# A change to a kernel

A Trainium2 kernel in raw Bass. Each change is traced through the code before it is run; then its result is given, and at the end why.

## The inputs

From the reference program:

~~~python
D_MODEL = 1024
BATCH = 1
SEQ = 256
DEPTH = 2
CHUNK = 64
Q_BLOCK = 128
HEAD_DIM = 64
ROPE_DIM = HEAD_DIM // 4
ROPE_THETA = 500000.0
RMS_EPS = 1e-6
A_HEADS = D_MODEL // (2 * HEAD_DIM)
A_WIDTH = A_HEADS * HEAD_DIM
B_HEADS = D_MODEL // (4 * HEAD_DIM)
B_QK_WIDTH = B_HEADS * 2 * HEAD_DIM
B_VDIM = 2 * HEAD_DIM
B_WIDTH = B_HEADS * B_VDIM
C_WIDTH = D_MODEL // 2
CONV_W = 3
D_HEADS = D_MODEL // (2 * HEAD_DIM)
D_WIDTH = D_HEADS * HEAD_DIM
D_LEFT_CHUNKS = 8
D_BAND = (D_LEFT_CHUNKS + 1) * CHUNK
REL_CLIP = 128
X_HEADS = 4
X_HEAD_DIM = D_MODEL // X_HEADS
N_MEM = 256
D_FF = 2816
N_EVEN = (DEPTH + 1) // 2
N_ODD = DEPTH // 2
EVEN_SIZES = (A_WIDTH, A_WIDTH, A_WIDTH, A_HEADS, B_QK_WIDTH, B_QK_WIDTH, B_WIDTH)
ODD_SIZES = (C_WIDTH, C_WIDTH, C_WIDTH, D_WIDTH, D_WIDTH, D_WIDTH)
EVEN_IN = 3 * A_WIDTH + A_HEADS + 2 * B_QK_WIDTH + B_WIDTH
ODD_IN = 3 * C_WIDTH + 3 * D_WIDTH
EVEN_MIX = A_WIDTH + B_WIDTH
ODD_MIX = C_WIDTH + D_WIDTH
DEPTH_2 = 1
def setup_inputs(seed=0):
    out = dict(first_inputs(seed))
    for name, value in second_inputs(seed + 1).items():
        if name != "x":
            out[name + "_2"] = value
    return out
def setup_inputs(seed=0):
    import zlib
    import numpy as np
    out = dict(_drawn_inputs(seed))
    spreads = {}
    factors = {'odd_qk_gains': 8.0,
     'x_qk_gains': 5.368,
     'norm_mix_2': 8.0,
     'sinks_2': 40.457,
     'lam_re_2': 64.0,
     'lam_im_2': 52.568,
     'log_step_2': 60.296,
     'b_re_2': 64.0,
     'b_im_2': 64.0,
     'c_re_2': 64.0,
     'c_im_2': 64.0,
     'norm_ffn_2': 3.965,
     'norm_final_2': 7.986}
    for name, (base, spread) in spreads.items():
        noise = np.random.default_rng([zlib.crc32(name.encode()), seed]).standard_normal(out[name].shape)
        drawn = base * np.exp(spread * noise) if base else spread * noise
        out[name] = jnp.asarray(drawn.astype(out[name].dtype))
    for name, factor in factors.items():
        out[name] = (out[name] * factor).astype(out[name].dtype)
    return out
~~~

## The kernel

This version passes the check below. Parts that the changes do not touch are left out, as marked.

~~~python
import math
from contextlib import ExitStack
import numpy as np
import concourse.bass as bass
from concourse import mybir
F32 = mybir.dt.float32
F32R = mybir.dt.float32r
I32 = mybir.dt.int32
ALU = mybir.AluOpType
ACT = mybir.ActivationFunctionType
AX = mybir.AxisListType.X
P = 128
# ... lines 13 to 18 left out
SLOT = 1024
NRAW = 4
NSPLIT = 3
# ... lines 22 to 32 left out
CONST_N = 904 + 128
# ... lines 34 to 57 left out
    def take(self):
        out, self.free = self.free, []
        return out
    def put(self, *toks):
        self.free += toks
# ... lines 63 to 66 left out
    def next(self):
        b = self.bufs[self.n % len(self.bufs)]
        self.n += 1
        return b
class Queue:
    def __init__(self, eng, sem):
        self.eng, self.sem, self.count, self.seen = eng, sem, 0, {}
    def wait(self, toks):
# ... lines 75 to 84 left out
    def op(self, fn, after=(), inc=True):
        self.wait(after)
        ins = fn(self.eng)
        if not inc:
            return None
        self.count += 1
        ins.then_inc(self.sem, 1)
        return (self.sem, self.count)
    def last(self):
        return (self.sem, self.count) if self.count else None
# ... lines 95 to 97 left out
def build_in(nc, D, ctx, plan):
    def sb(name, shape, dt=F32):
        return ctx.enter_context(nc.sbuf_tensor(name, shape, dt))
    def newsem(name):
        return ctx.enter_context(nc.semaphore(name))
    pe = Queue(nc.tensor, newsem("s_pe"))
# ... lines 104 to 106 left out
    sp = Queue(nc.sync, newsem("s_sp"))
    dsem = {}
    def dma(q, out, in_, name, after=()):
        if name not in dsem:
            dsem[name] = [newsem("d_" + name), 0]
        d = dsem[name]
        d[1] += 16
        q.wait(after)
        q.eng.dma_start(out, in_).then_inc(d[0], 16)
        return (d[0], d[1])
    def snapshot():
        return [q.last() for q in (pe, act, dve, pool)]
    raw = [sb(f"raw{i}", [P, SLOT]) for i in range(NRAW)]
# ... lines 120 to 122 left out
    hT = [sb(f"hT{i}", [P, 8, 256], F32R) for i in range(2)]
# ... lines 124 to 126 left out
    S_rot = Rot([R1[:, 512 * i:512 * i + 512] for i in range(4)])
# ... lines 128 to 130 left out
    R2 = sb("R2", [P, 4096])
    xkT = R2[:, 0:2048].rearrange("p (k t) -> p k t", k=8)
    xv = R2[:, 2048:4096].rearrange("p (t n) -> p t n", t=2)
    vsb = sb("vsb", [P, 2, 512])
    O = sb("O", [P, 2, 1024])
    M = sb("M", [P, 2, 1024])
    cumT = M[0:8, 0, 512:1024].rearrange("p (a n) -> p a n", a=2)
    biasA = sb("biasA", [P, 8, 256])
    biasB = sb("biasB", [P, 8, 256])
    gates = [xkT.rearrange("p k t -> p (k t)").rearrange("p (t n) -> p t n", t=2), xv, O[:, :, :]]
    fs_rot = Rot([biasA[:, 2 * i:2 * i + 2, :].rearrange("p a b -> p (a b)") for i in range(4)])
    fa_rot = Rot([biasB[:, 2 * i:2 * i + 2, :].rearrange("p a b -> p (a b)") for i in range(4)])
    sqj_rot = Rot([sb(f"sqj{i}", [P, 512])[:, :] for i in range(2)])
    cst = sb("cst", [P, CONST_N])
    gcol = sb("gcol", [P, 112])
    rows = sb("rows", [112, P])
    st = sb("st", [P, 1700])
    evg = sb("evg", [P, 4, 64])
    odg = sb("odg", [P, 2, 64])
# ... lines 150 to 156 stand in the diff
    ssr = R1[0:16, 2304:2688].rearrange("p (a n) -> p a n", a=3)
    lsr = R1[0:16, 2688:2690]
    rope = sb("rope", [P, 2, 2, 8])
    rtmp_rot = Rot([sb(f"rtmp{i}", [P, 4, 8, 8])[:, :, :, :] for i in range(1)])
# ... lines 161 to 173 stand in the diff
    gcount = [0]
    tb = [banks[4], banks[5], banks[6]]
    tcount = [0]
# ... lines 177 to 183 stand in the diff
        assert stn[0] <= 1700, stn
        return st[:, stn[0] - n:stn[0]]
    ident = cst[:, 0:128]
    tri = cst[:, 128:256]
    ones = cst[:, 256:384]
    maskc = cst[:, 384:640]
    maskb = cst[:, 640:896]
    inv8 = cst[:, 896:904]
    flip = cst[:, 904:1032]
    def sel(h, n):
        return cst[0:8, h:h + 1].to_broadcast([8, n])
    def v(d):
# ... lines 196 to 202 stand in the diff
            dma(sp, rows[88:96, :], v("norm_ffn_2").rearrange("l (k p) -> (l k) p", p=P), "rows"),
            dma(sp, rows[96:108, :], v("odd_conv_w").rearrange("o w (k p) -> (o w k) p", p=P), "rows"),
            dma(sp, rows[108:112, :], v("d_skip_2").rearrange("l (k p) -> (l k) p", p=P), "rows")][-1]
    tsm = [dma(pool, evg[:, :, :].rearrange("p a b -> p (a b)"), bc_rows(v("even_qk_gains"), 256), "sm"),
# ... lines 207 to 213 stand in the diff
           dma(pool, ssr[:, 1, :], v("lam_im_2").rearrange("l (j a) p -> (l j) (a p)", a=2), "sm"),
           dma(pool, lsr[:, :], v("log_step_2").rearrange("l (j a) -> (l j) a", a=2), "sm")][-1]
    tz = pool.op(lambda e: e.memset(BL[:, :, :, :], 0.0))
    for ri, nm in enumerate(("b_re_2", "b_im_2")):
        src = v(nm).rearrange("l (j a) p h -> a p (l j) h", a=2)
        for a in range(2):
            tbl = dma(pool, BL[64 * a:64 * a + 64, ri, :, 16 * a:16 * a + 16], src[a], "bl", [tz])
# ... lines 221 to 225 left out
    def advance(upto):
        if plan is None:
            return
        while stage["split"] < min(upto + 1, len(plan)):
            j = stage["split"]
            while stage["loaded"] < min(j + NRAW, len(plan)):
                i = stage["loaded"]
                stage["loaded"] += 1
                name, l, k0, nk, pieces = plan[i]
# ... lines 235 to 252 left out
    def piece(name, l, k0, nk, pieces):
        j = stage["used"]
        stage["used"] += 1
        entry = (name, l, k0, nk, tuple(pieces))
        order.append(entry)
        if plan is not None:
            assert plan[j] == entry, (plan[j], entry)
        advance(j + NSPLIT - 1)
        n = nk * sum(w for _, w in pieces)
        hi, lo = (a[j % NSPLIT][:, 0:n].rearrange("p (k n) -> p k n", k=nk) for a in (whi, wlo))
        return hi, lo, splittok.get(j, []), j
    def release(j, tok):
        spfree[j % NSPLIT] = tok
    def per_piece(width):
        return SLOT // width
    def products(bank_ap, a, b, start, stop, after, inc, skip=False):
        (ah, al), (bh, bl) = a, b
        pe.op(lambda e: e.matmul(bank_ap, ah, bh, start=start, stop=False, skip_group_check=skip), after, inc=False)
        pe.op(lambda e: e.matmul(bank_ap, ah, bl, start=False, stop=False, skip_group_check=skip), inc=False)
        return pe.op(lambda e: e.matmul(bank_ap, al, bh, start=False, stop=stop, skip_group_check=skip), inc=inc)
# ... lines 273 to 278 stand in the diff
                return got
# ... lines 280 to 286 stand in the diff
            hi, lo, tok, j = piece(W[0], W[1], k0, nk, pieces)
            if k0 and middle:
                middle()
                middle = None
            for kk in range(nk):
                kt = k0 + kk
# ... lines 293 to 299 stand in the diff
            release(j, r)
# ... lines 301 to 307 stand in the diff
            nk = min(per_piece(width), KT - k0)
            hi, lo, tok, j = piece(W[0], W[1], k0, nk, pieces)
            for kk in range(nk):
                kt = k0 + kk
# ... lines 312 to 318 stand in the diff
                        done[m // 2] = r
            release(j, r)
        return pair, done
    def rsqrt(src, n, after):
        y, t = stat(n), stat(n)
        yi, ti = y.bitcast(I32), t.bitcast(I32)
        r = dve.op(lambda e: e.tensor_scalar(ti, src.bitcast(I32), 1, None, ALU.logical_shift_right), after)
        r = dve.op(lambda e: e.tensor_scalar(yi, ti, -1.0, 1597463007.0, ALU.mult, ALU.add), [r])
        for _ in range(3):
            r = dve.op(lambda e: e.tensor_tensor(t, y, y, ALU.mult), [r])
            r = dve.op(lambda e: e.scalar_tensor_tensor(out=t, in0=t, scalar=-0.5, in1=src, op0=ALU.mult,
                                                        op1=ALU.mult), [r])
            r = dve.op(lambda e: e.scalar_tensor_tensor(out=y, in0=t, scalar=1.5, in1=y, op0=ALU.add,
                                                        op1=ALU.mult), [r])
        return y, r
    def rstd(ss, n, count, after):
        ms = stat(n)
# ... lines 336 to 348 stand in the diff
            r = dve.op(lambda e: e.tensor_copy(hi, src), list(after) + list(free))
# ... lines 350 to 390 stand in the diff
        if pick == "act" or (pick is None and evac_n[0] % 2):
            return act.op(lambda e: e.activation(dst, src, ACT.Copy), after)
        return dve.op(lambda e: e.tensor_copy(dst, src), after)
    def add_x(bank, t, n0, scale, tok):
        r = dve.op(lambda e: e.scalar_tensor_tensor(out=x[:, t, n0:n0 + 512], in0=bank.ap[:, :], scalar=scale,
                                                    in1=x[:, t, n0:n0 + 512], op0=ALU.mult, op1=ALU.add), [tok])
        bank.put(r)
        return r
    def both(T, k0=0):
        return lambda kt, t: tuple(a[:, k0 + kt, t * P:(t + 1) * P] for a in T)
# ... lines 401 to 415 stand in the diff
        nch = F // (P * per)
        acc = banks[0:4]
        pair = (banks[4], banks[5])
        accfree = [b.take() for b in acc]
        aTfree = [oTb.take(), []]
        aTfree[1] = list(aTfree[0])
        tcnt = [0]
        made = {}
        def turn(c, toks, bufs):
            def go():
                out = []
                for g in range(per // 2):
                    b = banks[6 + tcnt[0] % 2]
                    tcnt[0] += 1
                    fb = b.take()
                    for i in range(2):
                        for t in range(2):
                            jj = 2 * g + i
# ... lines 434 to 436 left out
                    hi, lo = flat(oT, 4 * (c % 2) + 2 * g, 2)
# ... lines 438 to 462 left out
        fin = [None] * 4
        middle = None
        for c in range(nch):
            pcs = [(256 * c, 256), (F + 256 * c, 256)] if gated else [(512 * c, 512)]
            _, done = gemm(both(hT), 8, (names[0], l), pcs, hr, pair, middle)
            toks, bufs = [], []
            for t in range(2):
# ... lines 470 to 478 left out
                pair[t].put(r)
                s.put(r)
                toks.append(r)
                bufs.append(a)
# ... lines 483 to 496 stand in the diff
    pending = []
    late = []
    def finish_late():
        while late:
            f, into = late.pop(0)
# ... lines 502 to 519 left out
    def head_prep(bank, tok, nh, hd, gain, dst, k0, t, rope_on=False, dstfree=()):
# ... lines 521 to 523 left out
        ss = stat(nh)
# ... lines 525 to 527 left out
        r = dve.op(lambda e: e.tensor_tensor(n3, bank.ap[:, 0:w].rearrange("p (h d) -> p h d", h=nh),
                                             rs.unsqueeze(2).to_broadcast([P, nh, hd]), ALU.mult), [r])
        bank.put(r)
        r = pool.op(lambda e: e.tensor_tensor(n3, n3, gain.unsqueeze(1).to_broadcast([P, nh, hd]), ALU.mult),
                    [r, tsm])
        if rope_on:
            tmp = rtmp_rot.next()
            ft = tmp.take()
            q = tmp.ap
# ... lines 537 to 543 stand in the diff
            tmp.put(r)
        nt = w // P
        def finish():
            b = nextbank()
            fb = b.take()
            for i in range(nt):
                r2 = pe.op(lambda e, i=i: e.transpose(b.ap[:, i * P:(i + 1) * P], sq.ap[:, i * P:(i + 1) * P], ident),
                           [r, tgc] + fb, inc=(i == nt - 1))
            r3 = evac(dst[:, k0:k0 + nt, t * P:(t + 1) * P], b.ap[:, 0:nt * P].rearrange("p (k n) -> p k n", k=nt),
# ... lines 553 to 557 left out
    def softmax_group(s, nh, nk, tok, sink=None):
        s3 = s.ap[:, 0:nh * nk].rearrange("p (h k) -> p h k", h=nh)
        nm, sm = stat(nh), stat(nh)
# ... lines 561 to 578 left out
        fb = b.take()
# ... lines 580 to 662 left out
    def transpose_out(src_cols, k0, toks, oT_free):
        out = []
        for g in range(2):
# ... lines 666 to 673 left out
            hi, lo = flat(oT, k0 + 2 * g, 2)
# ... lines 675 to 679 left out
    tg = {}
    b0 = nextbank()
    r = pe.op(lambda e: e.transpose(b0.ap[:, 0:112], rows[:, :], cst[0:112, 0:112]), [tcst, trow])
    tgc = dve.op(lambda e: e.tensor_copy(gcol[:, :], b0.ap[:, 0:112]), [r])
    b0.put(tgc)
    def trig_prep():
        r = dve.op(lambda e: e.tensor_copy(posf[:, :], posr[:, :]), [tsm])
        r0 = dve.op(lambda e: e.tensor_copy(ssr[:, 2, :].rearrange("p (a n) -> p a n", a=2),
                                            lsr[:, :].unsqueeze(2).to_broadcast([16, 2, 64])), [tsm])
        b = nextbank()
        fb = b.take()
        pe.op(lambda e: e.transpose(b.ap[:, 0:2], posf[:, :], cst[0:2, 0:2]), [r, tcst] + fb, inc=False)
        for i in range(3):
            r = pe.op(lambda e, i=i: e.transpose(b.ap[:, 16 + 16 * i:32 + 16 * i], ssr[:, i, :], cst[0:16, 0:16]),
# ... lines 694 to 700 stand in the diff
        for t in range(2):
            r = dve.op(lambda e, t=t: e.tensor_scalar(ang[:, 8 * t:8 * t + 8], inv8, raw[:, t:t + 1], None, ALU.mult),
                       [r])
        r = dve.op(lambda e: e.tensor_tensor(ang[:, 16:32], li, SM[:, 0, :], ALU.mult), [r, rdt])
        k, kh, kl, pk = stat(32), stat(32), stat(32), pieces_of_two_pi()
        r = dve.op(lambda e: e.tensor_scalar(k, ang, 1.0 / TWO_PI, MAGIC, ALU.mult, ALU.add), [r])
        r = dve.op(lambda e: e.tensor_scalar(k, k, MAGIC, None, ALU.subtract), [r])
        r = dve.op(lambda e: e.tensor_scalar(kh, k, 1.0 / 2048, MAGIC, ALU.mult, ALU.add), [r])
        r = dve.op(lambda e: e.tensor_scalar(kh, kh, MAGIC, 2048.0, ALU.subtract, ALU.mult), [r])
        r = dve.op(lambda e: e.tensor_tensor(kl, k, kh, ALU.subtract), [r])
        for kk, pp in ((kh, pk[0]), (kl, pk[0]), (kh, pk[1]), (kl, pk[1]), (kh, pk[2]), (kl, pk[2]), (k, pk[3])):
# ... lines 712 to 715 left out
        na = stat(32)
        r2 = dve.op(lambda e: e.tensor_scalar(na, ang, -1.0, None, ALU.mult), [r])
        r2 = dve.op(lambda e: e.tensor_tensor(na, na, ang, ALU.min), [r2])
        r2 = dve.op(lambda e: e.tensor_scalar(na, na, math.pi / 2, None, ALU.add), [r2])
        sn, cs = stat(32), stat(32)
        r1 = act.op(lambda e: e.activation(sn, ang, ACT.Sin), [r])
        r2 = act.op(lambda e: e.activation(cs, na, ACT.Sin), [r2])
        r = dve.op(lambda e: e.tensor_copy(rope[:, 0, :, :].rearrange("p a b -> p (a b)"), cs[:, 0:16]), [r2])
        tro = dve.op(lambda e: e.tensor_copy(rope[:, 1, :, :].rearrange("p a b -> p (a b)"), sn[:, 0:16]), [r1])
# ... lines 725 to 728 left out
        rm = act.op(lambda e: e.activation(SM[:, 1, :], w[0], ACT.Exp), [r])
        def tt(o, a, b_, op, after):
            return dve.op(lambda e: e.tensor_tensor(o, a, b_, op), after)
# ... lines 732 to 734 left out
        tt(w[2], lr, lr, ALU.mult, [])
        r = tt(w[3], li, li, ALU.mult, [])
        r = tt(w[2], w[2], w[3], ALU.add, [r])
        rd = dve.op(lambda e: e.reciprocal(w[2], w[2]), [r])
        r = tt(w[3], w[0], lr, ALU.mult, [rd])
        r = tt(w[4], w[1], li, ALU.mult, [])
        r = tt(w[3], w[3], w[4], ALU.add, [r])
        r = tt(SM[:, 4, :], w[3], w[2], ALU.mult, [r])
        r = tt(w[4], w[1], lr, ALU.mult, [r])
# ... lines 744 to 758 stand in the diff
            for J in range(4):
                r2 = pe.op(lambda e, b=b, ri=ri, J=J: e.transpose(
                    b.ap[:, J * P:(J + 1) * P], BL[:, ri, 4 * J:4 * J + 4, :].rearrange("p j h -> p (j h)"), ident),
                    [r] + fb, inc=(J == 3))
            tbt = dve.op(lambda e, b=b, ri=ri: e.tensor_copy(BT[:, ri, :, :].rearrange("p J c -> p (J c)"), b.ap[:, :]),
# ... lines 764 to 771 stand in the diff
    def phase_table(J):
        t = pq0[J % 2]
        r = [pool.op(lambda e: e.tensor_copy(t[:, ri, :, 0:1], SM[:, 2 + ri, 4 * J:4 * J + 4].unsqueeze(2)),
                     [tg["sm"], spilled.get(J - 2)]) for ri in range(2)]
        n = 1
        while n < 256:
            c, s = t[:, 0, :, 0:n], t[:, 1, :, 0:n]
            cw = t[:, 0, :, n - 1:n].to_broadcast([P, 4, n])
            sw = t[:, 1, :, n - 1:n].to_broadcast([P, 4, n])
            u1, u2 = tabs[:, 0, :, 0:n], tabs[:, 1, :, 0:n]
            for out, (a, b_), op in ((0, (cw, sw), ALU.subtract), (1, (sw, cw), ALU.add)):
                ra = pool.op(lambda e: e.tensor_tensor(u1, c, a, ALU.mult), r)
# ... lines 784 to 787 left out
        spilled[J] = dma(pool, spill[J], early[J % 2].rearrange("p k t -> p (k t)"), f"spill{J}", [ro])
    def load_table(J):
        src = spill[J].rearrange("p (r n) -> p r n", r=2)
        dst = M[:, :, :] if J % 2 == 0 else kT.rearrange("p (r j) n -> p r (j n)", r=2)
        ptab[J] = dma(pool, dst, src, f"tab{J % 2}", pqb[J % 2].take() + [spilled[J]])
    def mem_load():
        fr = xnb.take()
# ... lines 795 to 801 stand in the diff
    def cross_kv_fillers(l):
        W = ("x_w_kv", l)
        xg_r = []
        out = {"k": [], "v": []}
        xkfree = xkv.take()
        txg = dma(pool, xg[:, :, :].rearrange("p a b -> p (a b)"), bc_rows(v("x_qk_gains")[l], 512), "xg", xgfree[:])
        def chunk(c):
            def start():
                pair, done = gemm(both(mT), 8, W, [(512 * c, 512)], mready[:])
# ... lines 811 to 826 left out
        fillers.extend([chunk(c) for c in range(4)])
        return out, KG
    xgfree = []
    def cross_attention(xready, l, kvout, KG):
        hr = norm_T(x, xready, (5 * l + 2) * 8, hTb)
# ... lines 832 to 842 left out
        ready = qr + kvout["k"]
# ... lines 844 to 880 left out
        outr = []
# ... lines 882 to 886 left out
        toks, pl = project_x(both(oT), 8, ("x_w_o", l), outr, 1.0)
        oTb.put(pl)
        return toks
    def even_mixer(xready):
        hr = norm_T(x, xready, 8, hTb)
        snap = snapshot() + R1free
        W = ("even_w_in", 0)
        lhs = both(hT)
        qr, vr = [], []
        def chunk_qk(c0, gi, dst, rope_on, acc, dfree):
            pair, done = gemm(lhs, 8, W, [(c0, 512)], hr)
# ... lines 898 to 929 stand in the diff
                per = 512 // nk
                for h0 in range(0, 8, per):
                    b = nextbank()
                    fb = b.take()
                    for i in range(per):
                        h = h0 + i
                        pe.op(lambda e, b=b, i=i, h=h, nk=nk: e.matmul(
                            b.ap[:, i * nk:(i + 1) * nk], sel(h, P), cumT[:, 1, 0:nk], start=True, stop=False),
                            [r1] + fb, inc=False)
# ... lines 939 to 953 left out
        pair, done = gemm(lhs, 8, W, [(1024, 512)], hr)
# ... lines 955 to 960 left out
        R = {}
# ... lines 962 to 991 left out
        outr = transpose_out(0, 0, ot, oTf)
# ... lines 993 to 1003 left out
        fin = []
# ... lines 1005 to 1069 left out
        toks, pl = project_x(both(oT), 8, ("even_w_out", 0), outr, 1.0)
# ... lines 1071 to 1073 left out
    vfree = Buf(None)
    mem_read = []
    def odd_mixer(xready):
        hr = norm_T(x, xready, (5 + 1) * 8, hTb)
        snap = snapshot()
        W = ("odd_w_in", 0)
        lhs = both(hT)
# ... lines 1081 to 1096 left out
        for n, (c0, dst) in enumerate(((1536, qT), (2048, kT))):
# ... lines 1098 to 1100 left out
        pair, done = gemm(lhs, 8, W, [(2560, 512)], hr)
# ... lines 1102 to 1109 left out
        R = {}
        uc = biasB
        def f_conv(which, c0):
            def start():
# ... lines 1114 to 1116 left out
                def consume():
# ... lines 1118 to 1143 left out
                    else:
                        R["o"] = []
                        for m in range(2):
# ... lines 1147 to 1150 left out
                            hi, lo = flat(oT, 2 * m, 2)
# ... lines 1152 to 1155 left out
        fillers.extend([f_conv("c", 512), f_conv("h", 1024), f_conv("b", 0)])
        kvout, KG = cross_kv_fillers(1)
        q_at = lambda h, t: qT[64 * (h % 2):64 * (h % 2) + 64, h // 2, t * P:(t + 1) * P]
        k_at = lambda h, nk: kT[64 * (h % 2):64 * (h % 2) + 64, h // 2, 0:nk]
        def bias_at(heads, t):
            return biasA[:, heads[0]:heads[-1] + 1:2, 256 - P * (t + 1):256], tbias
        ot = head_attention(q_at, k_at, lambda h, kt: vsb[:, kt, 64 * h:64 * h + 64], qr, vr, bias_at, snap, 512)
# ... lines 1163 to 1169 stand in the diff
    def second_mixer(xready):
        hr = norm_T(x, xready, 80, hTb)
        snap = snapshot()
        W = ("w_in_2", 0)
        lhs = both(hT)
        rhs = lambda kt: tuple(a[:, kt, :] for a in hT)
        tal = [dma(pool, (biasA, biasB)[i][:, :, :], v("alibi")[i], f"al{i}", snap) for i in range(2)]
        tzc = [pool.op(lambda e: e.memset(CL[ri], 0.0), snap) for ri in range(2)][-1]
        for ri, nm in enumerate(("c_re_2", "c_im_2")):
            src = v(nm).rearrange("l (J g) h p -> g h (l J) p", g=8)
# ... lines 1180 to 1220 left out
        pair, done = gemm_T(rhs, 8, W, [(768, 512)], hr)
# ... lines 1222 to 1245 left out
        slices.extend(f_gate(c) for c in range(4))
# ... lines 1247 to 1277 left out
        slices.extend(f_gate(c) for c in (4, 5))
# ... lines 1279 to 1289 left out
            for b in rot.bufs:
                b.put(*snap2)
        crbuf = [Buf(CR[:, i]) for i in range(2)]
        tcr = {}
        def project_of(J):
            buf = crbuf[J % 2]
            fc = buf.take()
            for ri in range(2):
                b = nextbank()
                r = pe.op(lambda e: e.transpose(b.ap[:, 0:P], CL[ri][:, J, :], ident), [tcl] + b.take())
                dst = bass.AP(buf.ap.tensor, buf.ap.offset + 512 * ri, [[2048, P], [160, 4], [1, 32]])
                r = dve.op(lambda e: e.tensor_scalar(dst, b.ap[:, 0:P].rearrange("p (j c) -> p j c", j=4),
                                                     -1.0 if ri else 1.0, None, ALU.mult), [r, tzr] + fc)
                b.put(r)
            tcr[J] = r
# ... lines 1305 to 1317 stand in the diff
            T1, T2 = T.ap[:, 0], T.ap[:, 1]
            dve.op(lambda e: e.tensor_tensor(T1, b3, c, ALU.mult), [r, ptab[J]] + T.take())
            r = dve.op(lambda e: e.tensor_tensor(T2, b3, s, ALU.mult))
            b.put(r)
            r1 = pool.op(lambda e: e.tensor_tensor(X.ap[:, 0, :], T1[:, 0, :], T2[:, 1, :], ALU.add), [r] + X.take())
            r2 = pool.op(lambda e: e.tensor_tensor(X.ap[:, 1, :], T1[:, 1, :], T2[:, 0, :], ALU.subtract), [r])
            return T, X, (r1, r2)
        def turn_forth(J, jj, T, X, rx):
            mg = SM[:, 1, 4 * J + jj:4 * J + jj + 1].to_broadcast([P, 256])
# ... lines 1327 to 1338 left out
            r1 = pool.op(lambda e: e.tensor_tensor(X.ap[:, 0, :], T1[:, 0, :], T2[:, 1, :], ALU.subtract), [r])
# ... lines 1340 to 1342 left out
        def project(J, jj, X, rh):
            fy = ob.take() if jj == 0 else []
            for ri in range(2):
                r = pe.op(lambda e: e.matmul(
                    ob.ap[:, 0:256], crbuf[J % 2].ap[:, ri, P * jj:P * jj + P], X.ap[:, ri, :],
                    start=(jj == 0 and ri == 0), stop=(jj == 3 and ri == 1)), rh + [tcr[J]] + fy, inc=(ri == 1))
            X.put(r)
            if jj < 3:
                return
            crbuf[J % 2].put(r)
            r = dve.op(lambda e: e.scalar_tensor_tensor(
                out=zin[:, J, :], in0=uT[:, J, :], scalar=gcol[:, 108 + J:109 + J], in1=ob.ap[:, 0:256], op0=ALU.mult,
                op1=ALU.add), [r] + snap2)
            ob.put(r)
            rz.append(r)
            if J + 2 < 4:
# ... lines 1359 to 1373 stand in the diff
        drain_fill()
        fh = hTb.take()
        for J in range(4):
            rz2[J] = halves(hT[0][:, J, :], hT[1][:, J, :], zin[:, J, :], [rz2[J]], fh)
        gated(both(oT), 4, ("w_o_swa_2", 0), outa, 0)
# ... lines 1379 to 1402 left out
        outr = []
        fo = oTb.take()
        for c in range(2):
            for g in range(2):
                b = nextbank()
                fb = b.take()
                for i in range(2):
                    for t in range(2):
                        col = 512 * c + (2 * g + i) * P
                        r = pe.op(lambda e, i=i, t=t, col=col, b=b: e.transpose(
                            b.ap[:, (2 * i + t) * P:(2 * i + t + 1) * P], M[:, t, col:col + P], ident),
                            [mtok[(c, t)]] + fb, inc=(i == 1 and t == 1))
                k0 = 4 * c + 2 * g
                hi, lo = flat(oT, k0, 2)
                r2 = halves(hi, lo, b.ap[:, :], [r], fo)
                b.put(r2)
                outr.append(r2)
        toks, pl = project_x(both(oT), 8, ("w_out_2", 0), outr, 1.0)
# ... lines 1421 to 1440 stand in the diff
    tok = ffn(tok, (5 + 4) * 8, 1, ("ffn2_w_in", "ffn2_w_out"), 2816, True, 0.5)
    tok = second_mixer(tok)
    tok = ffn(tok, 88, 0, ("w_ff1_2", "w_ff2_2"), 4096, False, 1.0)
    fsn = snapshot()
    tgf = dma(pool, M[:, 0, :], bc_rows(v("norm_final_2"), 1024), "gf", fsn)
    r, tr = row_rstd(x, tok)
    ends = []
# ... lines 1448 to 1454 stand in the diff
    return order
NAMES = ['x', 'mem', 'positions', 'ln_gains', 'ffn1_w_in', 'ffn1_w_out', 'ffn2_w_in', 'ffn2_w_out', 'even_w_in',
         'even_f_bias', 'even_qk_gains', 'even_lambda', 'even_subln_gain', 'even_w_out', 'odd_w_in', 'odd_conv_w',
         'odd_qk_gains', 'odd_rel_bias', 'odd_w_out', 'x_w_q', 'x_w_kv', 'x_qk_gains', 'x_w_o', 'norm_mix_2', 'w_in_2',
         'sinks_2', 'lam_re_2', 'lam_im_2', 'log_step_2', 'b_re_2', 'b_im_2', 'c_re_2', 'c_im_2', 'd_skip_2',
# ... lines 1460 to 1482 left out
    _, plan = program(None)
    nc, _ = program(plan)
    r = run(nc, [arrays], core_ids=[0])
    return np.asarray(r.results[0]["out"])
~~~

## The check

Each version is built for the chip and then run in the instruction-level simulator with its race detector on. The run must end, and the outputs must be finite and agree with the reference within bounds. A version can fail by a data race, a semaphore race, a deadlock, NaN or inf, wrong values, a read of memory that it has not written, or a refusal by the build. The simulator fills memory that was never written with NaN and refuses most reads of bytes that still belong to an earlier tile. The race detector takes semaphore waits and drains, with what follows from them, as order. Queue order serves between TensorE's matmuls and transposes, except in the row-tile case below; on another engine it does not order a compute instruction's write after an earlier compute instruction's read, whatever the distance. It also counts as data races, when nothing orders them, two engines on one PSUM bank and 32-partition quadrant, reads included; two matmuls from different row tiles of one tiling mode into one bank and quadrant; and two Pool instructions in which different Q7 cores both read or both write the same 16 partitions, the cores being counted from each operand's start partition. A wait on an engine's compute instruction covers its earlier compute instructions. Most reads of SBUF or PSUM bytes last written under another tensor's name are refused, padding included.

## Change 1, to the kernel above

~~~diff
--- before.py
+++ after.py
@@ -150,7 +150,7 @@
     xg = sb("xg", [P, 2, 256])
     sublng = sb("sublng", [P, 128])
     lamp = sb("lamp", [P, 4, 64])
-    fbias = sb("fbias", [P, 8])
+    fbias = sb("fbias", [8, 1])
     sinkb = sb("sinkb", [P, 8])
     posr = R1[0:2, 2048:2176].bitcast(I32)
     posf = R1[0:2, 2176:2304]
@@ -161,13 +161,13 @@
     SM = sb("SM", [P, 8, 16])
     BT = sb("BT", [P, 2, 4, 128])
     CR = biasA[:, :, :].rearrange("p (c r a) n -> p c r (a n)", c=2, r=2)
-    BL = biasB[:, 0:4, :].rearrange("p a (b h) -> p (a b) h", h=32).rearrange("p (r j) h -> p r j h", r=2)
+    BL = R2[:, 0:1024].rearrange("p (r j h) -> p r j h", r=2, h=32)
     CL = [b.ap.rearrange("p (j n) -> p j n", j=4) for b in sqj_rot.bufs]
     early = [qT, kT]
     pq0 = [a.rearrange("p (r j) n -> p r j n", r=2) for a in early]
     pq = [M[:, :, :].rearrange("p r (j n) -> p r j n", j=4), pq0[1]]
     spill = nc.dram_tensor("phases", (4, P, 2048), F32, kind="Internal").ap()
-    tabs = M[:, 0, :].rearrange("p (a j n) -> p a j n", a=2, j=4)
+    tabs = vsb[:, :, :].rearrange("p a (j n) -> p a j n", j=4)
     uT = vsb[:, :, :].rearrange("p a n -> p (a n)").rearrange("p (k t) -> p k t", k=4)
     banks = [Buf(ctx.enter_context(nc.psum_tensor(f"b{i}", [P, 512], F32))) for i in range(8)]
     gpair = [(banks[0], banks[1]), (banks[2], banks[3])]
@@ -177,7 +177,7 @@
     ob = banks[7]
     def nextbank():
         tcount[0] += 1
-        return tb[(tcount[0] - 1) % 3]
+        return tb[(tcount[0] - 1) % len(tb)]
     stn = [0]
     def stat(n):
         stn[0] += n
@@ -196,7 +196,7 @@
         return D[d]
     def bc_rows(ap1d, n):
         return bass.AP(ap1d.tensor, ap1d.offset, [[0, P], [1, n]])
-    tx = [dma(sp, x[:, t, :], v("x").rearrange("b (t p) d -> t p (b d)", p=P)[t], f"x{t}") for t in range(2)]
+    tx = [[dma(sp, x[:, t, :], v("x").rearrange("b (t p) d -> t p (b d)", p=P)[t], f"x{t}")] * 2 for t in range(2)]
     tcst = dma(sp, cst[:, :], v("consts"), "cst")
     trow = [dma(sp, rows[0:80, :], v("ln_gains").rearrange("l j (k p) -> (l j k) p", p=P), "rows"),
             dma(sp, rows[80:88, :], v("norm_mix_2").rearrange("l (k p) -> (l k) p", p=P), "rows"),
@@ -207,7 +207,7 @@
            dma(pool, odg[:, :, :].rearrange("p a b -> p (a b)"), bc_rows(v("odd_qk_gains"), 128), "sm"),
            dma(pool, sublng[:, :], bc_rows(v("even_subln_gain"), 128), "sm"),
            dma(pool, lamp[:, :, :].rearrange("p a b -> p (a b)"), bc_rows(v("even_lambda"), 256), "sm"),
-           dma(pool, fbias[:, :], bc_rows(v("even_f_bias"), 8), "sm"),
+           dma(pool, fbias[:, :], v("even_f_bias").rearrange("a b -> b a"), "sm"),
            dma(pool, sinkb[:, :], bc_rows(v("sinks_2"), 8), "sm"),
            dma(pool, posr[:, :], v("positions").rearrange("b (t p) -> (b t) p", p=P), "sm"),
            dma(pool, ssr[:, 0, :], v("lam_re_2").rearrange("l (j a) p -> (l j) (a p)", a=2), "sm"),
@@ -273,6 +273,8 @@
     def nextpair():
         gcount[0] += 1
         return gpair[(gcount[0] - 1) % 2]
+    def at(ready, kt, KT):
+        return [ready[kt * len(ready) // KT]]
     def gemm(*args):
         for got in gemm_steps(*args):
             if got:
@@ -280,7 +282,7 @@
     def gemm_steps(lhs, KT, W, pieces, lhs_ready, pair=None, middle=None):
         pair = pair or nextpair()
         width = sum(w for _, w in pieces)
-        first = list(lhs_ready) + pair[0].take() + pair[1].take()
+        first = pair[0].take() + pair[1].take()
         done = [None, None]
         for k0 in range(0, KT, per_piece(max(width, 256))):
             nk = min(per_piece(max(width, 256)), KT - k0)
@@ -293,7 +295,7 @@
                 for t in range(2):
                     last = kt == KT - 1 or (kk == nk - 1 and t == 1)
                     r = products(pair[t].ap[:, 0:width], lhs(kt, t), (hi[:, kk, :], lo[:, kk, :]), kt == 0,
-                                 kt == KT - 1, tok + first, last)
+                                 kt == KT - 1, tok + first + at(lhs_ready, kt, KT), last)
                     first = []
                     if kt == KT - 1:
                         done[t] = r
@@ -301,7 +303,7 @@
             yield (pair, done) if k0 + nk == KT else None
     def gemm_T(rhs, KT, W, pieces, rhs_ready, mtiles=4):
         pair = nextpair()
-        first = list(rhs_ready) + pair[0].take() + pair[1].take()
+        first = pair[0].take() + pair[1].take()
         done = [None, None]
         width = sum(w for _, w in pieces)
         for k0 in range(0, KT, per_piece(width)):
@@ -312,7 +314,7 @@
                 for m in range(mtiles):
                     cs = slice(P * m, P * m + P)
                     r = products(pair[m // 2].ap[:, 256 * (m % 2):256 * (m % 2) + 256], (hi[:, kk, cs], lo[:, kk, cs]),
-                                 rhs(kt), kt == 0 and m % 2 == 0, kt == KT - 1, tok + first,
+                                 rhs(kt), kt == 0 and m % 2 == 0, kt == KT - 1, tok + first + at(rhs_ready, kt, KT),
                                  kt == KT - 1 or (kk == nk - 1 and m == mtiles - 1), True)
                     first = []
                     if kt == KT - 1:
@@ -336,13 +338,33 @@
         r = dve.op(lambda e: e.tensor_scalar(ms, ss, 1.0 / count, 1e-6, ALU.mult, ALU.add), after)
         return rsqrt(ms, n, [r])
     def row_rstd(src, ready):
-        ss = stat(2)
+        ss = stat(4).rearrange("p (t n) -> p t n", t=2)
+        ms = stat(2)
+        fx = xnb.take()
         ra = []
         for t in range(2):
-            r = act.op(lambda e, t=t: e.activation(O[:, t, :], src[:, t, :], ACT.Square, accum_out=ss[:, t:t + 1]),
-                       [ready[t]] + xnb.take())
-            ra.append(r)
-        return rstd(ss, 2, 1024, ra)
+            for n in range(2):
+                cs = slice(512 * n, 512 * n + 512)
+                ra.append(act.op(lambda e: e.activation(O[:, t, cs], src[:, t, cs], ACT.Square,
+                                                        accum_out=ss[:, t, n:n + 1]), [ready[t][n]] + fx))
+        y, u, h = stat(2), stat(2), stat(2)
+        yi, ui = y.bitcast(I32), u.bitcast(I32)
+        r = dve.op(lambda e: e.tensor_tensor(ms, ss[:, :, 0], ss[:, :, 1], ALU.add), ra)
+        r = dve.op(lambda e: e.tensor_scalar(ms, ms, 1.0 / 1024, 1e-6, ALU.mult, ALU.add), [r])
+        rh = dve.op(lambda e: e.tensor_scalar(h, ms, -0.5, None, ALU.mult), [r])
+        r = dve.op(lambda e: e.tensor_scalar(ui, ms.bitcast(I32), 1, None, ALU.logical_shift_right), [r])
+        r = dve.op(lambda e: e.tensor_scalar(yi, ui, -1.0, 1597463007.0, ALU.mult, ALU.add), [r])
+        r = [[r, rh]] * 2
+        for _ in range(3):
+            for t in range(2):
+                yt, ut = y[:, t:t + 1], u[:, t:t + 1]
+                r[t] = [dve.op(lambda e: e.scalar_tensor_tensor(out=ut, in0=yt, scalar=h[:, t:t + 1], in1=yt,
+                                                                op0=ALU.mult, op1=ALU.mult), r[t])]
+            for t in range(2):
+                yt, ut = y[:, t:t + 1], u[:, t:t + 1]
+                r[t] = [dve.op(lambda e: e.scalar_tensor_tensor(out=yt, in0=ut, scalar=1.5, in1=yt, op0=ALU.add,
+                                                                op1=ALU.mult), r[t])]
+        return y, r
     xnb = Buf(O)
     def halves(hi, lo, src, after, free=(), turn=0):
         if turn:
@@ -350,41 +372,37 @@
         else:
             r = act.op(lambda e: e.activation(hi, src, ACT.Copy), list(after) + list(free))
         return dve.op(lambda e: e.tensor_tensor(lo, src, hi.bitcast(F32), ALU.subtract), [r] + list(free))
-    def norm_T(src, ready, g0, dst):
-        r, tr = row_rstd(src, ready)
-        fr = []
-        tn = [dve.op(lambda e: e.tensor_scalar(O[:, 0, :], src[:, 0, :], r[:, 0:1], None, ALU.mult), [tr] + fr),
-              act.op(lambda e: e.activation(O[:, 1, :], src[:, 1, :], ACT.Copy, scale=r[:, 1:2]), [tr] + fr)]
+    def norm_rows(src, ready):
+        y, r = row_rstd(src, ready)
+        return [dve.op(lambda e: e.tensor_scalar(O[:, 0, :], src[:, 0, :], y[:, 0:1], None, ALU.mult), r[0]),
+                act.op(lambda e: e.activation(O[:, 1, :], src[:, 1, :], ACT.Copy, scale=y[:, 1:2]), r[1])]
+    def norm_turn(tn, g0, dst):
         fd = dst.take()
         out = []
-        for t in range(2):
-            for g in range(2):
-                b = nextbank()
-                fb = b.take()
-                for i in range(4):
-                    kt = 4 * g + i
-                    r2 = pe.op(lambda e, b=b, i=i, kt=kt, t=t: e.transpose(
-                        b.ap[:, i * P:(i + 1) * P], O[:, t, kt * P:(kt + 1) * P], ident), [tn[t], tgc] + fb,
-                        inc=(i == 3))
-                s = S_rot.next()
-                fs = s.take()
-                s3 = s.ap.rearrange("p (k n) -> p k n", k=4)
-                if t == 0:
-                    r3 = dve.op(lambda e: e.tensor_tensor(
-                        s3, b.ap[:, :].rearrange("p (k n) -> p k n", k=4),
-                        gcol[:, g0 + 4 * g:g0 + 4 * g + 4].unsqueeze(2).to_broadcast([P, 4, P]), ALU.mult), [r2] + fs)
-                else:
-                    for i in range(4):
-                        kt = 4 * g + i
-                        r3 = act.op(lambda e: e.activation(s3[:, i, :], b.ap[:, i * P:(i + 1) * P], ACT.Copy,
-                                                           scale=gcol[:, g0 + kt:g0 + kt + 1]), [r2] + fs)
-                b.put(r3)
-                hi, lo = (dst.ap[n][:, 4 * g:4 * g + 4, t * P:(t + 1) * P] for n in range(2))
-                r3 = halves(hi, lo, s3, [r3], fd, t)
-                s.put(r3)
-                out.append(r3)
-        xnb.put(r2)
+        for g in range(4):
+            b = nextbank()
+            fb = b.take()
+            for i in range(2):
+                for t in range(2):
+                    kt = 2 * g + i
+                    r = pe.op(lambda e: e.transpose(b.ap[:, (2 * i + t) * P:(2 * i + t + 1) * P],
+                                                    O[:, t, kt * P:(kt + 1) * P], ident), [tn[t], tgc] + fb,
+                              inc=(i == 1 and t == 1))
+            kts = [2 * g, 2 * g + 1]
+            gain = [gcol[:, g0 + kt:g0 + kt + 1] for kt in kts]
+            src = [b.ap[:, 256 * i:256 * i + 256] for i in range(2)]
+            hi, lo = ([a[:, kt, :] for kt in kts] for a in dst.ap)
+            for i in range(2):
+                rh = act.op(lambda e: e.activation(hi[i], src[i], ACT.Copy, scale=gain[i]), [r] + fd)
+            for i in range(2):
+                out.append(dve.op(lambda e: e.scalar_tensor_tensor(out=lo[i], in0=src[i], scalar=gain[i],
+                                                                   in1=hi[i].bitcast(F32), op0=ALU.mult,
+                                                                   op1=ALU.subtract), [rh] + fd))
+            b.put(out[-1])
+        xnb.put(r)
         return out
+    def norm_T(src, ready, g0, dst):
+        return norm_turn(norm_rows(src, ready), g0, dst)
     evac_n = [0]
     def evac(dst, src, after, pick=None):
         evac_n[0] += 1
@@ -401,15 +419,15 @@
     def flat(T, k0, n):
         return [a[:, k0:k0 + n, :].rearrange("p k t -> p (k t)") for a in T]
     def project_x(lhs, KT, W, ready, scale):
-        toks = [None, None]
+        toks = [[None] * 2 for _ in range(2)]
         for c in range(2):
             pair, done = gemm(lhs, KT, W, [(512 * c, 512)], ready)
             for t in range(2):
-                toks[t] = add_x(pair[t], t, 512 * c, scale, done[t])
+                toks[t][c] = add_x(pair[t], t, 512 * c, scale, done[t])
         return toks, pe.last()
     hTb = Buf(hT)
     oTb = Buf(oT)
-    def ffn(xready, g0, l, names, F, gated, scale):
+    def ffn(xready, g0, l, names, F, gated, scale, between={}):
         hr = norm_T(x, xready, g0, hTb)
         snap = snapshot()
         per = 2 if gated else 4
@@ -483,14 +501,18 @@
             if c:
                 output(c - 1)
             middle = turn(c, toks, bufs)
+            if c in between:
+                tb[:] = banks[6:8]
+                between[c]()
+                tb[:] = banks[4:7]
         hTb.put(pe.last())
         middle()
         output(nch - 1)
         oTb.put(pe.last())
-        toks = [None, None]
+        toks = [[None] * 2 for _ in range(2)]
         for t in range(2):
             for n in range(2):
-                toks[t] = add_x(acc[2 * t + n], t, 512 * n, scale, fin[2 * t + n])
+                toks[t][n] = add_x(acc[2 * t + n], t, 512 * n, scale, fin[2 * t + n])
         return toks
     fillers = []
     slices = []
@@ -537,7 +559,7 @@
             x1, x2 = n3[:, :, 0:8], n3[:, :, 8:16]
             cb = rope[:, 0, t, :].unsqueeze(1).to_broadcast([P, nh, 8])
             sb_ = rope[:, 1, t, :].unsqueeze(1).to_broadcast([P, nh, 8])
-            rr = [dve.op(lambda e, i=i, a=a, b=b: e.tensor_tensor(q[:, i, :, :], a, b, ALU.mult), [r, trope] + ft)
+            rr = [dve.op(lambda e, i=i, a=a, b=b: e.tensor_tensor(q[:, i, :, :], a, b, ALU.mult), [r, tg["rope"]] + ft)
                   for i, (a, b) in enumerate(((x1, cb), (x2, sb_), (x2, cb), (x1, sb_)))][-1]
             dve.op(lambda e: e.tensor_tensor(x1, q[:, 0, :, :], q[:, 1, :, :], ALU.subtract), [rr])
             r = dve.op(lambda e: e.tensor_tensor(x2, q[:, 2, :, :], q[:, 3, :, :], ALU.add), [rr])
@@ -694,7 +716,8 @@
                       [r0], inc=(i == 2))
         ang = stat(32)
         raw = stat(64)
-        r = dve.op(lambda e: e.tensor_copy(raw[:, :], b.ap[:, 0:64]), [r])
+        dve.op(lambda e: e.tensor_copy(raw[:, 0:2], b.ap[:, 0:2]), [r])
+        r = dve.op(lambda e: e.tensor_copy(raw[:, 16:64], b.ap[:, 16:64]), [r])
         b.put(r)
         rdt = act.op(lambda e: e.activation(SM[:, 0, :], raw[:, 48:64], ACT.Exp), [r])
         lr, li = raw[:, 16:32], raw[:, 32:48]
@@ -744,15 +767,22 @@
         r = tt(w[5], w[0], li, ALU.mult, [])
         r = tt(w[4], w[4], w[5], ALU.subtract, [r])
         tf = tt(SM[:, 5, :], w[4], w[2], ALU.mult, [r])
+        tg["sm"] = tf
+        return tro
+    def input_matrices():
+        tf = tg["sm"]
+        def tt(o, a, b_, op, after):
+            return dve.op(lambda e: e.tensor_tensor(o, a, b_, op), after)
         fre = SM[:, 4, :].unsqueeze(2).to_broadcast([P, 16, 32])
         fim = SM[:, 5, :].unsqueeze(2).to_broadcast([P, 16, 32])
-        tA, tB, tC, tD = (biasA[:, 2 * i:2 * i + 2, :].rearrange("p a (b h) -> p (a b) h", h=32) for i in range(4))
+        tA, tB, tC, tD = (R2[:, 1024 + 512 * i:1536 + 512 * i].rearrange("p (j h) -> p j h", h=32) for i in range(4))
         tt(tA, BL[:, 0, :, :], fre, ALU.mult, [tf, tbl])
         tt(tB, BL[:, 1, :, :], fim, ALU.mult, [])
         tt(tC, BL[:, 1, :, :], fre, ALU.mult, [])
         r = tt(tD, BL[:, 0, :, :], fim, ALU.mult, [])
         tt(BL[:, 0, :, :], tA, tB, ALU.subtract, [r])
-        r = tt(BL[:, 1, :, :], tC, tD, ALU.add, [r])
+        return tt(BL[:, 1, :, :], tC, tD, ALU.add, [r])
+    def input_turn(r):
         for ri in range(2):
             b = nextbank()
             fb = b.take()
@@ -764,8 +794,7 @@
                          [r2])
             b.put(tbt)
         tg["bt"] = tbt
-        tg["sm"] = tf
-        return tro
+        xkv.put(tbt)
     pqb = [Buf(p) for p in pq]
     ptab = {}
     spilled = {}
@@ -795,7 +824,7 @@
         tm = [dma(pool, M[:, t, :], v("mem").rearrange("b (t p) d -> t p (b d)", p=P)[t], "mem", fr + mfree[:])
               for t in range(2)]
         xnb.put(*fr)
-        return [tm[-1], tm[-1]]
+        return [[tm[-1]] * 2] * 2
     mfree = []
     mTb = Buf(mT)
     xkv = Buf(None)
@@ -898,32 +927,26 @@
             def consume():
                 return [head_prep(pair[t], done[t], 8, 64, evg[:, gi, :], dst, 0, t, rope_on, dfree) for t in range(2)]
             return consume
-        pair, done = gemm(lhs, 8, W, [(1536, 8)], hr)
-        fz, fn_, lf = [], [], []
-        for t in range(2):
-            z, na, mn = stat(8), stat(8), stat(8)
-            r = dve.op(lambda e, t=t, z=z: e.tensor_tensor(z, pair[t].ap[:, 0:8], fbias[:, :], ALU.add), [done[t], tsm])
-            pair[t].put(r)
-            r = dve.op(lambda e, z=z, na=na: e.tensor_scalar(na, z, -1.0, None, ALU.mult), [r])
-            r = dve.op(lambda e, z=z, na=na: e.tensor_tensor(na, na, z, ALU.min), [r])
-            rm = dve.op(lambda e, z=z, mn=mn: e.tensor_scalar(mn, z, 0.0, None, ALU.min))
-            r = act.op(lambda e, na=na: e.activation(na, na, ACT.Exp), [r])
-            fz.append((na, mn, r, rm))
-        for t in range(2):
-            na, mn, r, rm = fz[t]
-            r = act.op(lambda e, na=na: e.activation(na, na, ACT.Ln, bias=1.0), [r])
-            lg = stat(8)
-            r = dve.op(lambda e, na=na, mn=mn, lg=lg: e.tensor_tensor(lg, mn, na, ALU.subtract), [r, rm])
-            lf.append((lg, r))
+        b = nextbank()
+        fb = b.take()
+        for k0 in range(0, 8, 4):
+            hi, lo, tok, j = piece(W[0], W[1], k0, 4, [(1536, 8)])
+            for kk in range(4):
+                r = products(b.ap[0:8, 0:256], (hi[:, kk, :], lo[:, kk, :]), tuple(a[:, k0 + kk, :] for a in hT),
+                             k0 + kk == 0, k0 + kk == 7, tok + fb + [hr[k0 + kk]], kk == 3)
+            release(j, r)
+        z, na = (M[0:8, 1, 512 + 256 * i:768 + 256 * i] for i in range(2))
+        r = dve.op(lambda e: e.tensor_scalar(z, b.ap[0:8, 0:256], fbias[:, :], None, ALU.add), [r, tsm] + mem_read)
+        b.put(r)
+        r = dve.op(lambda e: e.scalar_tensor_tensor(out=na, in0=z, scalar=-1.0, in1=z, op0=ALU.mult, op1=ALU.min), [r])
+        rm = dve.op(lambda e: e.tensor_scalar(z, z, 0.0, None, ALU.min), [r])
+        r = act.op(lambda e: e.activation(na, na, ACT.Exp), [r])
+        r = act.op(lambda e: e.activation(na, na, ACT.Ln, bias=1.0), [r])
+        r = dve.op(lambda e: e.tensor_tensor(z, z, na, ALU.subtract), [r, rm])
+        r = dve.op(lambda e: e.tensor_tensor_scan(cumT[:, 0, :], cst[0:8, 256:257].to_broadcast([8, 256]), z, 0.0,
+                                                  ALU.mult, ALU.add), [r])
+        r1 = dve.op(lambda e: e.tensor_scalar(cumT[:, 1, :], cumT[:, 0, :], -1.0, None, ALU.mult), [r])
         def logf_sums():
-            b = nextbank()
-            fb = b.take()
-            pe.op(lambda e: e.matmul(b.ap[0:8, 0:256], lf[0][0], cst[:, 128:384], start=True, stop=False),
-                  [lf[0][1], lf[1][1]] + fb, inc=False)
-            r = pe.op(lambda e: e.matmul(b.ap[0:8, 128:256], lf[1][0], tri, start=False, stop=True))
-            r1 = dve.op(lambda e: e.tensor_copy(cumT[:, 0, :], b.ap[0:8, 0:256]), [r] + mem_read)
-            r1 = dve.op(lambda e: e.tensor_scalar(cumT[:, 1, :], b.ap[0:8, 0:256], -1.0, None, ALU.mult), [r])
-            b.put(r1)
             tb_ = []
             for t in range(2):
                 nk = P * (t + 1)
@@ -1163,7 +1186,7 @@
         outr = transpose_out(512, 4, ot, oTf)
         vfree.put(pe.last())
         drain_fill()
-        outr += R["o"]
+        outr = R["o"] + outr
         toks, pl = project_x(both(oT), 8, ("odd_w_out", 0), outr, 1.0)
         oTb.put(pl)
         return toks, kvout, KG
@@ -1305,13 +1328,15 @@
         def phases(J, jj):
             tab = pqb[J % 2].ap
             return [tab[:, n, jj, :].unsqueeze(1).to_broadcast([P, 2, 256]) for n in range(2)]
-        def turn_back(J, jj):
+        def drive(J, jj):
             b = nextbank()
             fb = b.take()
             for ri in range(2):
                 r = pe.op(lambda e: e.matmul(
                     b.ap[:, 256 * ri:256 * ri + 256], BT[32 * jj:32 * jj + 32, ri, J, :],
                     uT[32 * jj:32 * jj + 32, J, :], start=True, stop=True), ru + [tg["bt"]] + fb, inc=(ri == 1))
+            return b, r
+        def turn_back(J, jj, b, r):
             c, s = phases(J, jj)
             b3 = b.ap[:, :].rearrange("p (a t) -> p a t", a=2)
             T, X = T_rot.next(), H_rot.next()
@@ -1359,15 +1384,17 @@
                 project_of(J + 2)
         project_of(0)
         project_of(1)
-        back, forth = {}, {}
+        driven, back, forth = {0: drive(0, 0)}, {}, {}
         for k in range(18):
-            if k >= 2:
-                project(*divmod(k - 2, 4), *forth.pop(k - 2))
+            if k + 1 < 16:
+                driven[k + 1] = drive(*divmod(k + 1, 4))
             if k < 16:
-                back[k] = turn_back(*divmod(k, 4))
+                back[k] = turn_back(*divmod(k, 4), *driven.pop(k))
             fill()
             if 1 <= k < 17:
                 forth[k - 1] = turn_forth(*divmod(k - 1, 4), *back.pop(k - 1))
+            if k >= 2:
+                project(*divmod(k - 2, 4), *forth.pop(k - 2))
         rz2 = []
         for J in range(4):
             rz2.append(act.op(lambda e, J=J: e.activation(zin[:, J, :], zin[:, J, :], ACT.Gelu_apprx_tanh), [rz[J]]))
@@ -1421,20 +1448,27 @@
         oTb.put(pl)
         return toks
     mready = []
-    tm = mem_load()
-    mready[:] = norm_T(M, tm, 3 * 8, mTb)
-    mfree.append(pe.last())
-    trope = trig_prep()
-    tok = ffn(tx, 0, 0, ("ffn1_w_in", "ffn1_w_out"), 2816, True, 0.5)
+    made = {}
+    def mem_rows():
+        made["rows"] = norm_rows(M, made["mem"])
+    def mem_turn(l):
+        mready[:] = norm_turn(made["rows"], (5 * l + 3) * 8, mTb)
+        mfree.append(pe.last())
+    def angles():
+        tg["rope"] = trig_prep()
+        made["in"] = input_matrices()
+    made["mem"] = mem_load()
+    tok = ffn(tx, 0, 0, ("ffn1_w_in", "ffn1_w_out"), 2816, True, 0.5,
+              {1: angles, 2: lambda: input_turn(made["in"]), 3: mem_rows, 4: lambda: mem_turn(0)})
     for J in range(4):
         phase_table(J)
-    mem_read.append(spilled[3])
+    mem_read.extend(made["rows"])
+    vfree.put(pool.last())
     R1free = [spilled[2], spilled[3]]
     tok, kvout, KG = even_mixer(tok)
     tok = cross_attention(tok, 0, kvout, KG)
-    tm = mem_load()
-    mready[:] = norm_T(M, tm, (5 + 3) * 8, mTb)
-    tok = ffn(tok, 4 * 8, 0, ("ffn2_w_in", "ffn2_w_out"), 2816, True, 0.5)
+    made["mem"] = mem_load()
+    tok = ffn(tok, 4 * 8, 0, ("ffn2_w_in", "ffn2_w_out"), 2816, True, 0.5, {2: mem_rows, 3: lambda: mem_turn(1)})
     tok = ffn(tok, 5 * 8, 1, ("ffn1_w_in", "ffn1_w_out"), 2816, True, 0.5)
     tok, kvout, KG = odd_mixer(tok)
     tok = cross_attention(tok, 1, kvout, KG)
@@ -1448,7 +1482,7 @@
     for t in range(2):
         rr = dve.op(lambda e, t=t: e.scalar_tensor_tensor(out=O[:, t, :], in0=x[:, t, :], scalar=r[:, t:t + 1],
                                                           in1=M[:, 0, :], op0=ALU.mult, op1=ALU.mult),
-                    [tr, tgf] + fsn)
+                    [tr[t], tgf] + fsn)
         ends.append(dma(sp, v("out").rearrange("b (t p) d -> t p (b d)", p=P)[t], O[:, t, :], f"out{t}", [rr]))
     sp.wait(ends)
     sp.wait(list(spilled.values()))
~~~

### Trace

1. Hunks in order.
   - `fbias` becomes [8,1].
   - `BL` moves to R2[:,0:1024] and `tabs` to vsb. `nextbank` takes its modulus from `len(tb)`.
   - `tx` becomes nested pairs, and the `fbias` load is transposed.
   - `at()` gives per-k waits in `gemm_steps` and `gemm_T`.
   - `row_rstd` is split by halves, and the norm becomes `norm_rows` and `norm_turn`.
   - `project_x` and `ffn` return 2x2 tokens; `ffn` gains `between`, which sets `tb` to banks 6 and 7 for a while.
   - The rope token is `tg["rope"]`. `raw` is copied in two parts.
   - `trig_prep` is split, with temporaries in R2[:,1024:3072] and `xkv.put(tbt)`.
   - `mem_load` tokens are nested. The forget gate is computed transposed, with z and na in M[0:8,1,512:1024].
   - The `outr` order changes in `odd_mixer`.
   - `turn_back` is split into `drive` and `turn_back`, with `drive` one step ahead and `project` last.
   - The top-level calls and the final scale's wait change.

2. Stat space: does `assert stn[0] <= 1700` still hold? `row_rstd` took 2+2+4 = 8 columns and now takes 4+2+2+2+2 = 12. It runs 13 times (mem 2, ffn 5, mixers 3, cross 2, final 1), so growth is 52. The gate drops 2*(24+8) = 64. The total falls.

3. `fbias[:, :]` is [8,1], on the partitions of `b.ap[0:8, 0:256]`, and `+ tsm` covers its load. The operand is a legal pointer scalar.

4. `BL`: 2*16*32 = 1024 columns, fully zeroed by `tz`, and the four loads wait on `[tz]`. `tA`..`tD` occupy 1024..3071 and are written before they are read. The write to BL[:,0] waits on `[r]` of tD, which covers the earlier VectorE reads. Later cross K work takes `xkv`, which now holds `tbt`.

5. `tabs` gives [P,2,4,128]. The largest n in `phase_table` is 128, so it fits. Readers of vsb in the mixer follow `snapshot()` and `vfree.put(pool.last())`.

6. `row_rstd`: the first Newton read waits on `[r, rh]`; each later one waits on its own chain. With h = -ms/2, u = y*h*y and y = (u+1.5)*y is the right step. O[:,0] is rewritten after `ra`, through the VectorE sum. No hazard appears.

7. `norm_turn`, g = 0: four transposes fill one bank; ScalarE writes hi[0] and hi[1]; VectorE waits `rh`, the second of those, then reads the same bank. The two engines never share the bank at one time. `b.put(out[-1])` follows both. Eight tokens come out, so `at(hr, kt, 8)` picks out[kt], which covers both row halves.

8. `at` with other lists: `second_mixer` builds four outr tokens with k0 = 0, 2, 4, 6, so kt*4//8 is right. In `odd_mixer`, R["o"] holds `flat(oT, 2*m, 2)`, hence it must come first, as it now does. The lines filling `outr` in `cross_attention` and the second half of `even_mixer` are left out.

9. `between`: `tb[:] = banks[6:8]` during c = 1..4, and `turn` uses banks[6 + tcnt % 2] through the same Buf objects. Each hook puts back every bank it takes before it returns, and pair 4, 5 and acc 0..3 are not touched. The restore to banks[4:7] follows at once.

10. Forget gate: k0 = 0 and 4, four k each; start at k 0, stop at 7. z waits on `mem_read`, which holds both row-norm tokens, so M's readers are done (the ScalarE one also covers the squares). The scan computes 1*state + z, the running sum. Both SBUF inputs start at partition 0. Values agree with the old form.

11. The final wait is `[tr[t], tgf] + fsn`, where `tr[t]` is itself a list. Whether `Queue.wait` accepts that lies in lines 75-84, left out; nothing is concluded.

12. Second mixer, bank ownership. Before, `turn_back` called `nextbank()`, ran the matmuls and reached `b.put(r)` itself. Now `drive` takes the bank and returns; the put comes one iteration later. Is a held bank handed out twice? `tb` has three entries: the only lines that change it are in `ffn`, which restores banks[4:7].

13. Iterations 0 and 1: `driven = {0: drive(0, 0)}`, then k = 0 issues drive(1) on the next bank, and turn_back(0) puts the first. Setting `fill()` aside, only one bank is held at a time between iterations.

14. Iteration k = 5: `driven[6] = drive(1, 2)` takes bank X, call number n. turn_back(5) puts the preceding bank. Then, under `if k >= 2`, `project(*divmod(3, 4))` is J = 0, jj = 3, so `if J + 2 < 4` calls `project_of(2)`. Its loop `for ri in range(2)` calls `nextbank()` twice: calls n+1 and n+2.

15. Iteration k = 6 begins with `driven[7] = drive(1, 3)`, call n+3, which modulo 3 is X again. X's put is in turn_back(6), which is traced after this. `fb = b.take()` therefore finds only what was put since drive(6) took it, which is nothing. The matmuls wait on `ru + [tg["bt"]] + fb`, all old tokens.

16. Can a bank taken inside `fill()` or the unseen part of `turn_forth` shift this harmlessly? No: whoever makes the third `nextbank()` call after n receives X, and at least three calls occur before turn_back(6). Extra calls only move the reuse earlier.

17. What orders the accesses? VectorE reads X in turn_back(6) (`T1, b3, c`, then `T2, b3, s`) after drive(6)'s token only. TensorE writes X in drive(7) with no wait on those reads, since they are not yet traced. Neither depends on the other. The Trainium skill's PSUM page says a TensorE write and a VectorE access of one bank and quadrant at once is a collision, which nothing stalls. In addition, drive(7) overwrites the products of drive(6).

18. The same happens at k = 9: `project(1, 3, ...)` calls `project_of(3)`, and drive(11) takes the bank drive(10) holds. The old order had `project` before a `turn_back` that took and returned its bank, so nothing was held across.

19. Weighing: steps 2 to 10 close on printed lines. Step 11 and the left-out `outr` lines stay unknown. The reuse of bank X is certain from the printed calls. Wrong values would follow too, but the unordered TensorE write against the VectorE read is met first. The forecast is a data race on a PSUM bank in the second mixer's scan loop.

Verdict before the run: it fails with a data race (chance of passing: 4 in 100).

### Result

The version failed with a data race.

~~~text
PsumBankConflict: PSUM bank conflict (core 0): PE WRITE(b6) and the earlier PE WRITE(b6) both use PSUM bank 6, partitions 0-31, and nothing orders them: the earlier instruction is PE instruction #6533 and engine PE is only synchronized with PE instructions through #6517. PSUM collision: two Tensor Engine matmuls from different row tiles (stationary operands at SBUF partitions 64 and 96, tiling mode 32x128) write the same PSUM bank quadrant (partitions 0-127 and 0-127) without ordering. The PE array runs different row tiles of one tiling mode concurrently; on trn2 this is NRT error 1004 (PSUM_COLLISION) at 4 or more fp32 columns per matmul and silently wrong sums at 1-2 columns.
Prior Instruction I-15451 :  PE Matmult out=[dt.float32@b6_set+256:[[512, 128], [1, 256]]] in=[dt.float32@vsb_set+65792:[[1024, 32], [1, 256]], dt.float32@BT_set+66176:[[1024, 32], [1, 128]]] start_tensor_calc=True stop_tensor_calc=True tile_size=(32, 128) tile_position=(64, 0)  update:S[s_pe]++1
Current Instruction I-15506 :  PE Matmult out=[dt.float32@b6_set:[[512, 128], [1, 256]]] in=[dt.float32@vsb_set+98560:[[1024, 32], [1, 256]], dt.float32@BT_set+98432:[[1024, 32], [1, 128]]] start_tensor_calc=True stop_tensor_calc=True tile_size=(32, 128) tile_position=(96, 0) 
~~~

## Trying a fix

Step 15 found it: bank 6 is X, the earlier matmul (`tile_position=(64, 0)`, `b6_set+256`) is drive(6)'s second, and the current one, from partition 96, is drive(7)'s first. The message names these two TensorE writes, not step 17's VectorE read. No `nextbank()` call may separate a drive from its turn_back.

~~~diff
--- before.py
+++ after.py
@@ -1387,6 +1387,4 @@
         driven, back, forth = {0: drive(0, 0)}, {}, {}
         for k in range(18):
-            if k + 1 < 16:
-                driven[k + 1] = drive(*divmod(k + 1, 4))
             if k < 16:
                 back[k] = turn_back(*divmod(k, 4), *driven.pop(k))
@@ -1396,4 +1394,6 @@
             if k >= 2:
                 project(*divmod(k - 2, 4), *forth.pop(k - 2))
+            if k + 1 < 16:
+                driven[k + 1] = drive(*divmod(k + 1, 4))
         rz2 = []
         for J in range(4):
~~~

Each drive is now followed at once by its turn_back, so `b.put(r)` comes before any later `nextbank()`, whatever `fill()` or `project_of` take. The drive is still issued in the iteration before. `project` still follows turn_back(k), so `H_rot` must hold three buffers; that is left out, but earlier projects ran without a report. The left-out `outr` lines and faults later in the run remain the main risk. Chance of passing: 80 in 100.

The patched version passed the check.

The run confirms that the reported fault is gone in the check; the patched version was not run on a chip. It cures the fault. "No `nextbank()` call may separate a drive from its turn_back" is too strict: bank X recurs only at the third call after its take. What is given up is `drive(k + 1)` ahead of `project(k - 2)`, and of whatever `fill()` issues in iteration k, on TensorE. Putting both of `project_of`'s transposes into one bank, untested, would take one call fewer; whether `fill()` or `turn_forth` adds a call in between lies in left-out lines.

## Why change 1 failed

The message gives the deciding rule, and the Trainium skill's PSUM page agrees: matmuls from different row tiles must not write one bank and quadrant at once. A chip is exposed to harm: error 1004, and here also an overwrite of products that VectorE has yet to read (not run).

Before the change, `turn_back` took and put the bank itself, so the next taker's `b.take()` held the VectorE token.

The trace in hindsight. The forecast was right. Steps 14 and 15 decided it, with the very pair `drive(1, 2)` and `drive(1, 3)`.

Step 19 is false in "the unordered TensorE write against the VectorE read is met first": the pair reported is two TensorE writes from different row tiles, and `drive(7)` is traced before `turn_back(6)` reads. Step 17 missed that row-tile rule, though the missing wait is the same.

The patched version keeps `[tr[t], tgf] + fsn` and the `outr` orders, which settles steps 8 and 11 for the check. It removes the k = 9 reuse of step 18 as well.

To carry over. When a rotating bank is taken earlier than before and put an iteration later, count every rotation call between take and put, rare branches included, against the number of banks. For TensorE writes from different row tiles of one tiling mode into one bank and quadrant, queue order does not protect the reused bank.
